# A change to a kernel

A Trainium2 kernel in Tile for eight cores. Each change is traced through the code before it is run; then its result is given, and at the end why.

## The reference

~~~python
import math
import jax, jax.numpy as jnp
from jax import lax
import numpy as np
D_MODEL = 1024
BATCH = 1
SEQ = 256
DEPTH = 2
HEAD_DIM = 64
V_DIM = 2 * HEAD_DIM
ATTN_W = D_MODEL // 2
N_HEADS = ATTN_W // V_DIM
QK_W = N_HEADS * 2 * HEAD_DIM
CONV_W = D_MODEL // 2
CONV_K = 3
N_CONV_GROUPS = 8
D_FF = (((8 * D_MODEL) // 3 + 255) // 256) * 256
NUM_BUCKETS = 32
MAX_EXACT = NUM_BUCKETS // 2
MAX_DISTANCE = 128
Q_BLOCK = 128
NORM_EPS = 1e-6
SUBLN_EPS = 1e-5
COL_SIZES = (QK_W, QK_W, ATTN_W, CONV_W, CONV_W, CONV_W, D_MODEL, D_MODEL)
IN_COLS = sum(COL_SIZES)
kernel_name = "hybrid_diffattn_shortconv_macaron"
def rmsnorm(x, g, eps=NORM_EPS):
    xf = x.astype(jnp.float32)
    y = xf * lax.rsqrt(jnp.mean(xf * xf, axis=-1, keepdims=True) + eps)
    return (y * g.astype(jnp.float32)).astype(x.dtype)
def swiglu(h, w_gate, w_up, w_down):
    return (jax.nn.silu(h @ w_gate) * (h @ w_up)) @ w_down
def t5_causal_bucket(dist):
    n = jnp.maximum(dist, 0)
    is_small = n < MAX_EXACT
    nf = jnp.maximum(n, MAX_EXACT).astype(jnp.float32)
    large = MAX_EXACT + (jnp.log(nf / MAX_EXACT) / math.log(MAX_DISTANCE / MAX_EXACT)
                         * (NUM_BUCKETS - MAX_EXACT)).astype(jnp.int32)
    large = jnp.minimum(large, NUM_BUCKETS - 1)
    return jnp.where(is_small, n, large)
def diff_attention(q1, q2, k1, k2, v, rel_bias, lam):
    T = q1.shape[2]
    n_blocks = T // Q_BLOCK
    k_pos = jnp.arange(T, dtype=jnp.int32)
    def one_block(i):
        start = i * Q_BLOCK
        q1b = lax.dynamic_slice_in_dim(q1, start, Q_BLOCK, axis=2)
        q2b = lax.dynamic_slice_in_dim(q2, start, Q_BLOCK, axis=2)
        q_pos = start + jnp.arange(Q_BLOCK, dtype=jnp.int32)
        dist = q_pos[:, None] - k_pos[None, :]
        bias = jnp.transpose(rel_bias.astype(jnp.float32)[t5_causal_bucket(dist)], (2, 0, 1))
        visible = dist >= 0
        s1 = jnp.einsum('bhqd,bhkd->bhqk', q1b, k1).astype(jnp.float32) + bias
        s2 = jnp.einsum('bhqd,bhkd->bhqk', q2b, k2).astype(jnp.float32) + bias
        p1 = jax.nn.softmax(jnp.where(visible, s1, -jnp.inf), axis=-1)
        p2 = jax.nn.softmax(jnp.where(visible, s2, -jnp.inf), axis=-1)
        p = (p1 - lam * p2).astype(v.dtype)
        return jnp.einsum('bhqk,bhkd->bhqd', p, v)
    out = lax.map(one_block, jnp.arange(n_blocks, dtype=jnp.int32))
    nb, b, h, qb, dv = out.shape
    return jnp.transpose(out, (1, 0, 3, 2, 4)).reshape(b, nb * qb, h, dv)
def causal_depthwise_conv(u, w):
    c = u.shape[-1]
    return lax.conv_general_dilated(
        u, w[:, None, :].astype(u.dtype), window_strides=(1,), padding=[(CONV_K - 1, 0)],
        dimension_numbers=('NWC', 'WIO', 'NWC'), feature_group_count=c)
def setup_float32(seed: int = 0) -> dict:
    key = jax.random.key(0)
    ks = jax.random.split(key, 24)
    nrm = lambda k, shape, fan_in, s=1.0: jax.random.normal(k, shape, jnp.float32) * (s * fan_in ** -0.5)
    gain = lambda k, shape: 1.0 + 0.05 * jax.random.normal(k, shape, jnp.float32)
    return {
        "x": jax.random.normal(ks[0], (BATCH, SEQ, D_MODEL), jnp.float32),
        "norm_ffn1_g": gain(ks[1], (DEPTH, D_MODEL)),
        "ffn1_w_gate": nrm(ks[2], (DEPTH, D_MODEL, D_FF), D_MODEL),
        "ffn1_w_up": nrm(ks[3], (DEPTH, D_MODEL, D_FF), D_MODEL),
        "ffn1_w_down": nrm(ks[4], (DEPTH, D_FF, D_MODEL), D_FF),
        "norm_mix_g": gain(ks[5], (DEPTH, D_MODEL)),
        "w_in": nrm(ks[6], (DEPTH, D_MODEL, IN_COLS), D_MODEL),
        "lambda_q1": 0.1 * jax.random.normal(ks[7], (DEPTH, HEAD_DIM), jnp.float32),
        "lambda_k1": 0.1 * jax.random.normal(ks[8], (DEPTH, HEAD_DIM), jnp.float32),
        "lambda_q2": 0.1 * jax.random.normal(ks[9], (DEPTH, HEAD_DIM), jnp.float32),
        "lambda_k2": 0.1 * jax.random.normal(ks[10], (DEPTH, HEAD_DIM), jnp.float32),
        "subln_g": gain(ks[11], (DEPTH, V_DIM)),
        "rel_bias": 0.5 * jax.random.normal(ks[12], (NUM_BUCKETS, N_HEADS), jnp.float32),
        "conv_w": nrm(ks[13], (DEPTH, CONV_K, CONV_W), CONV_K),
        "w_branch_attn": nrm(ks[14], (DEPTH, ATTN_W, D_MODEL), ATTN_W),
        "w_branch_conv": nrm(ks[15], (DEPTH, CONV_W, D_MODEL), CONV_W),
        "w_out": nrm(ks[16], (DEPTH, D_MODEL, D_MODEL), D_MODEL),
        "norm_ffn2_g": gain(ks[17], (DEPTH, D_MODEL)),
        "ffn2_w_gate": nrm(ks[18], (DEPTH, D_MODEL, D_FF), D_MODEL),
        "ffn2_w_up": nrm(ks[19], (DEPTH, D_MODEL, D_FF), D_MODEL),
        "ffn2_w_down": nrm(ks[20], (DEPTH, D_FF, D_MODEL), D_FF),
        "final_g": gain(ks[21], (D_MODEL,)),
    }
def reference_float32(x, norm_ffn1_g, ffn1_w_gate, ffn1_w_up, ffn1_w_down, norm_mix_g, w_in,
              lambda_q1, lambda_k1, lambda_q2, lambda_k2, subln_g, rel_bias, conv_w,
              w_branch_attn, w_branch_conv, w_out, norm_ffn2_g, ffn2_w_gate, ffn2_w_up,
              ffn2_w_down, final_g):
    B, T, _ = x.shape
    split_idx = list(np.cumsum(COL_SIZES)[:-1])
    q_scale = HEAD_DIM ** -0.5
    for l in range(DEPTH):
        lambda_init = 0.8 - 0.6 * math.exp(-0.3 * l)
        x = x + 0.5 * swiglu(rmsnorm(x, norm_ffn1_g[l]), ffn1_w_gate[l], ffn1_w_up[l], ffn1_w_down[l])
        h = rmsnorm(x, norm_mix_g[l])
        proj = h @ w_in[l]
        q, k, v, c_b, c_c, c_u, g_attn, g_conv = jnp.split(proj, split_idx, axis=-1)
        q = (q * q_scale).reshape(B, T, N_HEADS, 2, HEAD_DIM)
        k = k.reshape(B, T, N_HEADS, 2, HEAD_DIM)
        to_bhtd = lambda a: jnp.transpose(a, (0, 2, 1, 3))
        q1, q2 = to_bhtd(q[..., 0, :]), to_bhtd(q[..., 1, :])
        k1, k2 = to_bhtd(k[..., 0, :]), to_bhtd(k[..., 1, :])
        vh = to_bhtd(v.reshape(B, T, N_HEADS, V_DIM))
        lam = (jnp.exp(jnp.sum(lambda_q1[l].astype(jnp.float32) * lambda_k1[l].astype(jnp.float32)))
               - jnp.exp(jnp.sum(lambda_q2[l].astype(jnp.float32) * lambda_k2[l].astype(jnp.float32)))
               + lambda_init)
        attn = diff_attention(q1, q2, k1, k2, vh, rel_bias, lam)
        attn = rmsnorm(attn, subln_g[l], SUBLN_EPS) * (1.0 - lambda_init)
        y_attn = attn.reshape(B, T, ATTN_W) @ w_branch_attn[l]
        y_conv = (c_b * causal_depthwise_conv(c_c * c_u, conv_w[l])) @ w_branch_conv[l]
        merged = jax.nn.sigmoid(g_attn) * y_attn + jax.nn.sigmoid(g_conv) * y_conv
        x = x + merged @ w_out[l]
        x = x + 0.5 * swiglu(rmsnorm(x, norm_ffn2_g[l]), ffn2_w_gate[l], ffn2_w_up[l], ffn2_w_down[l])
    return rmsnorm(x, final_g)
_drawn_inputs = setup_float32
def setup_float32(seed=0):
    import zlib
    import numpy as np
    out = dict(_drawn_inputs(seed))
    spreads = {}
    factors = {'lambda_q2': 5.733}
    for name, (base, spread) in spreads.items():
        noise = np.random.default_rng([zlib.crc32(name.encode()), seed]).standard_normal(out[name].shape)
        drawn = base * np.exp(spread * noise) if base else spread * noise
        out[name] = __import__('jax').numpy.asarray(drawn.astype(out[name].dtype))
    for name, factor in factors.items():
        out[name] = (out[name] * factor).astype(out[name].dtype)
    return out
def setup_inputs():
    return {k: jnp.asarray(v).astype(jnp.bfloat16) for k, v in setup_float32(0).items()}
def reference(**inputs):
    out = reference_float32(**{k: v.astype(jnp.float32) for k, v in inputs.items()})
    return jax.tree.map(lambda v: v.astype(jnp.bfloat16), out)
~~~

## The kernel

This version passes the check below. Parts that the changes do not touch are left out, as marked.

~~~python
import contextlib
import math
import re
import ml_dtypes
import numpy as np
import concourse.bass as bass
from concourse import mybir
BF = mybir.dt.bfloat16
F32 = mybir.dt.float32
ACT = mybir.ActivationFunctionType
ALU = mybir.AluOpType
AX = mybir.AxisListType
ET = mybir.EngineType
GROUPS = [list(range(8))]
ALL = ("core_a", "core_b", "hbm")
DEPTH = 2
NEG = -30000.0
PEHZ = 1950.0
PASS = 128 / PEHZ
LEAD = 2.5
FILL = 0.5
WSTEP = 256
GSTEP = 1
DQ = 4
GATES = None
TUNE = None
def input_shard_spec():
    spec = {"rel_bias": (None, ("core_a", "core_b")),
            "conv_w": (None, None, ALL), "w_out": (None, ALL, None), "final_g": (ALL,)}
    for n in ("ffn1", "ffn2"):
        spec[n + "_w_gate"] = (None, None, ALL)
        spec[n + "_w_up"] = (None, None, ALL)
        spec[n + "_w_down"] = (None, ALL, None)
    for n in ("norm_mix_g", "norm_ffn2_g"):
        spec[n] = (None, ALL)
    for n in ("w_branch_attn", "w_branch_conv"):
        spec[n] = (None, None, ALL)
    return spec
def bucket(n):
    if n < 16:
        return n
    v = 16 + int(np.float32(np.log(np.float32(n) / np.float32(16))) / np.float32(math.log(8.0)) * np.float32(16))
    return min(v, 31)
class PT:
    def __init__(self, kind):
        self.kind, self.n, self.phys, self.left = "f", {"f": 512, "h": 256, "q": 128}[kind], None, 0
    def __getitem__(self, ix):
        return self.phys[:, 0:self.n][ix]
class Plan:
    LAT = 0.17
    def __init__(self, psum):
        self.ops, self.last_w, self.readers, self.psum, self.lead, self.gates = [], {}, {}, psum, 0.0, {}
    def op(self, eng, dur, fn, r=(), w=(), bias=0.0, lat=0.0, dma=0.0, after=(), t0=0.0, prio=0.0):
        o = dict(i=len(self.ops), eng=eng, dur=dur, fn=fn, bias=bias + self.lead, lat=lat, dma=dma, t0=t0, prio=prio, deps=set(), ps=[], alloc=[])
        key = lambda x: re.sub(r"_\d+$", "", x) if isinstance(x, str) else id(x)
        for x in r:
            k = key(x)
            assert k in self.last_w, x
            o["deps"].add(self.last_w[k])
            self.readers.setdefault(k, []).append(o["i"])
        for x in w:
            k = key(x)
            if k in self.last_w:
                o["deps"].add(self.last_w[k])
            for q in self.readers.get(k, ()):
                o["deps"].add(q)
            if isinstance(x, PT) and k not in self.last_w:
                o["alloc"].append(x)
            self.last_w[k], self.readers[k] = o["i"], []
        for x in list(r) + [x for x in w if x not in r]:
            if isinstance(x, PT):
                o["ps"].append(x)
                x.left += 1
        for a in after:
            o["deps"].add(a)
        o["deps"].discard(o["i"])
        self.ops.append(o)
        return o["i"]
    def sends(self):
        return [o["i"] for o in self.ops if o["eng"] == "POOL" and o["dma"] > 0.3 and o["deps"]]
    def solve(self):
# ... lines 82 to 88 left out
        def full(o):
            return o["dur"] + o["lat"] + o["dma"]
# ... lines 91 to 113 left out
        while left:
            best = None
            for e in engs:
                for i in pend[e]:
                    o = ops[i]
                    s = max(etime[e], ready_at[i])
                    if o["alloc"]:
# ... lines 121 to 130 left out
                        if not ok:
                            continue
                    cand = (round(max(s, 0), 2), -o["prio"] if o["prio"] else -(tail[i] + o["bias"]), i, s)
                    if best is None or cand < best:
                        best = cand
# ... lines 136 to 166 left out
            for j in succ[i]:
# ... lines 168 to 170 left out
                elif oj["eng"] == o["eng"]:
                    l = 0.1
                else:
                    l = self.LAT
                ready_at[j] = max(ready_at[j], fin + l)
# ... lines 176 to 182 left out
def kernel(tc, ins, outs):
# ... lines 184 to 187 left out
    for i in range(512):
        d = 255 - i
        oh[bucket(d) if d >= 0 else 32, i] = 1.0
    cp = np.zeros((128, 704), np.float32)
    for p in range(64):
# ... lines 193 to 196 left out
    rb_dram = nc.dram_tensor("rb_scratch", [1, 512], BF)
    es = contextlib.ExitStack()
    with es:
        P = es.enter_context(tc.sbuf_pool(name="p", bufs=1))
        PS = es.enter_context(tc.psum_pool(name="ps", bufs=1))
        banks = [PS.tile([128, 512], F32, name=f"bank{i}") for i in range(8)]
        plan = Plan({"f": [(0.0, t) for t in banks[:7]]})
        fill = banks[7]
        op = plan.op
        tiles = {}
        def sb(name, shape, dt=F32):
            if name not in tiles:
                tiles[name] = P.tile(shape, dt, name=name)
            return tiles[name]
        pid_s = nc.sync.partition_id()
        pid_v = nc.vector.partition_id()
# ... lines 213 to 215 left out
        ident = sb("ident", [128, 128], BF)
        nc.gpsimd.memset(ident[:], 0.0)
        nc.gpsimd.affine_select(out=ident[:], in_=ident[:], compare_op=ALU.not_equal, fill=1.0, base=0, pattern=[[-1, 128]], channel_multiplier=1)
        ones_bf = sb("ones_bf", [128, 128], BF)
        nc.vector.memset(ones_bf[:], 1.0)
# ... lines 221 to 224 left out
        def L(*keys):
            return [p for k in keys for p in parts[k]]
        def load(key, o, i, us, issue=0.45, bias=0.0, r=(), big=True, eng="SP", t0=0.0, prio=0.0):
            def fn():
                ins_ = {"SP": nc.sync, "ACT": nc.scalar, "POOL": nc.gpsimd}[eng].dma_start(out=o, in_=i)
                if big:
                    g = gate.get(q)
                    if g is not None:
                        tc.add_manual_dep(ins_.ins, made[g].ins.name,
                                          mybir.DependencyInfo(mybir.DependencyClass.Sync, mybir.DependencyReason.DATA), reason="pace")
                return ins_
            ks = parts.setdefault(key, [])
            ks.append(f"{key}.{len(ks)}")
            after = [loads[-DQ]] if big and len(loads) >= FREE_LOADS else []
            q = op(eng, issue, fn, r=r, w=(ks[-1],), lat=1.3, dma=us, after=after, bias=bias, t0=t0, prio=1000.0 - len(loads) if big else prio)
            if big:
                loads.append(q)
        FREE_LOADS = 18
# ... lines 243 to 252 left out
        for l in range(DEPTH):
            for n in ("ffn1", "ffn2"):
# ... lines 255 to 257 left out
                wgu[n, l] = P.tile([128, 8, 704], BF, name=f"wgu_{n}{l}")
                wdn[n, l] = P.tile([128, 3, 1024], BF, name=f"wdn_{n}{l}")
            win[l] = P.tile([128, 8, 832], BF, name=f"win{l}")
            wba[l] = P.tile([128, 4, 128], BF, name=f"wba{l}")
            wbc[l] = P.tile([128, 4, 128], BF, name=f"wbc{l}")
            wo[l] = P.tile([128, 1024], BF, name=f"wo{l}")
        def load_gu(n, l, part, step):
            d = ins[n + ("_w_gate" if part == 0 else "_w_up")][l].rearrange("(k p) n -> p k n", p=128)
            for k in range(0, 8, step):
                load(f"W{n}{l}{part}", wgu[n, l][:, k:k + step, part * 352:part * 352 + 352], d[:, k:k + step, :], 0.275 * step)
        def load_dn(n, l, parts_=2):
            d = ins[n + "_w_down"][l]
            for k in range(2):
                for c in range(0, 1024, 1024 // parts_):
                    load(f"W{n}{l}2", wdn[n, l][:, k, c:c + 1024 // parts_], d[k * 128:k * 128 + 128, c:c + 1024 // parts_], 0.78 / parts_)
            for c in range(0, 1024, 1024 // parts_):
                load(f"W{n}{l}2", wdn[n, l][0:96, 2, c:c + 1024 // parts_], d[256:352, c:c + 1024 // parts_], 0.6 / parts_)
        def load_mix(l):
            t = win[l]
            w = ins["w_in"][l].rearrange("(k p) n -> p k n", p=128)
            cs, cg = pid_s * 64, pid_s * 128
            for key, c0, n, base in (("Wk", 128, 128, hs + 512), ("Wq", 0, 128, hs), ("Wv", 256, 128, hs + 1024),
                                     ("Wc", 384, 64, cs + 2048), ("Wc", 448, 64, cs + 1536), ("Wu", 512, 64, cs + 2560),
                                     ("Wg", 576, 128, cg + 3072), ("Wg", 704, 128, cg + 4096)):
                step = WSTEP // n
                for k in range(0, 8, step):
                    load(f"{key}{l}", t[:, k:k + step, c0:c0 + n], w[:, k:k + step, bass.ds(base, n)], 1.46 * step * n / 1024)
            load(f"Wbc{l}", wbc[l][:], ins["w_branch_conv"][l].rearrange("(q a) n -> q a n", a=4), 0.4)
            wa = ins["w_branch_attn"][l].rearrange("(k p) n -> p k n", p=128)
# ... lines 287 to 294 left out
        A = dict(big=False, eng="ACT", issue=0.7)
        B = dict(big=False, eng="POOL", issue=0.8)
        load("rowsA", rowsA[:], ins["norm_ffn1_g"].rearrange("l (k p) -> (l k) p", p=128), 0.05, **A)
        op("POOL", 0.7, lambda: None, w=("ident.0",), prio=2000.0)
        op("POOL", 2.7, lambda: None, w=("library",), prio=1900.0)
        parts["ident"] = ["ident.0"]
        load("x0", xin[:, 0, :], xd[:, 0, :], 0.8)
# ... lines 302 to 321 left out
        c8, eps = sb("c8", [128, 1], BF), math.sqrt(128 * 1e-5)
        nc.vector.memset(c8[:], 0.0)
        nc.vector.memset(c8[0:1, :], float(bf(eps)))
        nc.vector.memset(c8[32:33, :], eps - float(bf(eps)))
        qbd, z, blank = {}, {}, []
        for b in range(2):
            qbd[b] = sb(f"qbd{b}", [128, 128], BF)
            blank += [qbd[b], sb(f"pTs{b}", [128, b + 1, 128], BF)]
        for l in range(DEPTH):
            for b in range(2):
                z[l, b] = sb(f"z{l}{b}", [128, 130], BF)
                blank.append(z[l, b])
        def blanks():
            for t in blank:
                nc.gpsimd.memset(t[:], 0.0)
        op("POOL", 1.25, blanks, w=[t.name for t in blank], t0=8.0)
        gT = sb("gT", [128, 16])
        gB = sb("gB", [128, 13])
        g1 = sb("g1", [128, 1])
        pt = PT("q")
        op("PE", 0.1, lambda: nc.tensor.matmul(pt[:, 0:16], rowsA[:], ident[0:16, 0:16], start=True, stop=True), r=L("rowsA", "ident"), w=(pt,), bias=100)
        op("DVE", 0.1, lambda: nc.vector.tensor_copy(gT[:], pt[:, 0:16]), r=(pt,), w=("gT",))
        op("DVE", 0.1, lambda: nc.vector.tensor_copy(g1[:], gT[:, bass.ds(pid_v + 8, 1)]), r=("gT",), w=("g1",), bias=-30, t0=13.0)
        pt2 = PT("q")
        op("PE", 0.1, lambda: nc.tensor.matmul(pt2[:, 0:13], rowsB[:], ident[0:13, 0:13], start=True, stop=True), r=L("rowsB", "ident"), w=(pt2,), t0=11.0)
        op("DVE", 0.1, lambda: nc.vector.tensor_copy(gB[:], pt2[:, 0:13]), r=(pt2,), w=("gB",))
        gh = sb("gh", [128, 2])
        sg = sb("sg", [128, 2])
        def misc():
            nc.vector.tensor_scalar(gh[:], gB[:, 2:4], 0.5, None, op0=ALU.mult)
            for l in range(DEPTH):
                nc.vector.tensor_scalar(sg[:, l:l + 1], gB[:, 5 + l:6 + l], (0.2 + 0.6 * math.exp(-0.3 * l)) * math.sqrt(128), None, op0=ALU.mult)
        op("DVE", 0.3, misc, r=("gB",), w=("gh", "sg"), bias=-20)
        cwd = sb("cwd", [128, DEPTH, 3, 128], BF)
        for l in range(DEPTH):
            for t in range(3):
                op("DVE", 0.14, lambda l=l, t=t, c=7 + 3 * l + t: nc.vector.tensor_scalar(cwd[:, l, t, :], ident[:], gB[:, c:c + 1], None, op0=ALU.mult),
                   r=["gB"] + L("ident"), w=(f"cwd.{l}{t}",), bias=-20, t0=40.0 * l)
        GAIN = [None, gB[:, 0:1], gB[:, 2:3], g1[:], gB[:, 1:2], gB[:, 3:4], gB[:, 4:5]]
        GSC = [None, gB[:, 0:1], gh[:, 0:1], g1[:], gB[:, 1:2], gh[:, 1:2], gB[:, 4:5]]
        rvec = sb("rvec", [1, 512], BF)
        pr = PT("f")
        op("PE", 0.45, lambda: nc.tensor.matmul(pr[0:1, :], rbs[:], ohs, start=True, stop=True), r=L("rbs", "cpk"), w=(pr,), t0=10.5)
        op("ACT", 0.5, lambda: nc.scalar.copy(rvec[:], pr[0:1, :]), r=(pr,), w=("rvec",), bias=-5)
        load("rbd", rb_dram[:], rvec[:], 0.02, r=("rvec",), big=False)
        biasm = []
        for b in range(2):
            nk = 128 * (b + 1)
            t = sb(f"biasm{b}", [128, nk], BF)
            src = rb_dram[0:1, bass.ds(192 - b * 128 - js, 1)]
            src = bass.AP(src.tensor, src.offset, [[0, 2], [1, 64], [1, nk]])
            load(f"biasm{b}", t[:], src, 0.3, r=L("rbd"), big=False)
            biasm.append(t)
        lpr, lsm, lex, nlam, coef = sb("lpr", [1, 4, 64]), sb("lsm", [1, 4]), sb("lex", [1, 4]), sb("nlam", [1, 2]), sb("coef", [128, 2])
        op("DVE", 0.35, lambda: nc.vector.tensor_tensor(lpr[:], lamv[:, 0:2, :, :].rearrange("o a l d -> o (a l) d"),
                                                        lamv[:, 2:4, :, :].rearrange("o a l d -> o (a l) d"), op=ALU.mult), r=L("lamv"), w=("lpr",), bias=-10, t0=14.0)
        op("DVE", 0.35, lambda: nc.vector.tensor_reduce(lsm[:], lpr[:], axis=AX.X, op=ALU.add), r=("lpr",), w=("lsm",), bias=-10)
        op("ACT", 0.1, lambda: nc.scalar.activation(lex[:], lsm[:], ACT.Exp), r=("lsm", "table"), w=("lex",), bias=-10)
        op("DVE", 0.07, lambda: nc.vector.tensor_tensor(nlam[:], lex[:, 2:4], lex[:, 0:2], op=ALU.subtract), r=("lex",), w=("nlam",), bias=-10)
        pl = PT("q")
        op("PE", 0.1, lambda: nc.tensor.matmul(pl[:, 0:2], ones8[0:1, :], nlam[:], start=True, stop=True), r=("nlam",), w=(pl,), bias=-10)
        def coefs():
            for l in range(DEPTH):
                nc.vector.tensor_scalar(coef[:, l:l + 1], pl[:, l:l + 1], -(0.8 - 0.6 * math.exp(-0.3 * l)), None, op0=ALU.add)
            nc.vector.memset(coef[0:64, :], 1.0)
        op("DVE", 0.3, coefs, r=(pl,), w=("coef",), bias=-10)
        shared, sem = [], {}
        def rbuf(shape, dt, name):
            t = P.tile(shape, dt, name=name)
            shared.append(t)
            return t
        def srows(name):
            t = rbuf([128, 128], F32, name)
            nc.vector.memset(t[:], 0.0)
            return t
        XB, SB, RB, MB, CB = {}, {}, {}, {}, {}
        for l in range(DEPTH):
            for b in range(2):
                for s in ("f1", "mx", "f2"):
                    if (s, l) != ("f1", 0):
                        XB[s, l, b] = rbuf([128, 8, 128], BF, f"X{s}{l}{b}")
# ... lines 403 to 406 left out
        for b in range(2):
            XB["fin", 2, b] = rbuf([128, 8, 128], BF, f"Xfin{b}")
            SB["fin", 2, b] = srows(f"Sfin{b}")
        def send(dst, src, src_key, us, bias=0.0, rows=128, **kw):
            def fn():
                s = sem[id(dst)]
                inc = cc.remote_dma_broadcast_einops(dst[0:rows], src, remote_sem=s, **kw)
                cc.wait_inc(s, inc, acquire=[dst[:]])
            op("POOL", 0.08, fn, r=(src_key,), w=(dst.name,), lat=0.75, dma=us, bias=bias)
        nt = nc.tensor
        xres = {}
        ORDER = [("f1", 0), ("mx", 0), ("f2", 0), ("f1", 1), ("mx", 1), ("f2", 1), ("fin", 2)]
        def mm(cols, ps, out_, lhs, rhs, r, step=2, wk=None):
            n = len(lhs)
            base = r
            for k0 in range(0, n, step):
                if wk is not None:
                    ks = parts[wk]
                    r = list(base) + sorted({ks[k * len(ks) // n] for k in range(k0, min(n, k0 + step))})
                def fn(k0=k0):
                    for k in range(k0, min(n, k0 + step)):
                        nt.matmul(out_(), lhs[k], rhs[k], start=(k == 0), stop=(k == n - 1))
                op("PE", min(step, n - k0) * cols / PEHZ, fn, r=r, w=(ps,))
        def rstd(s, l, b, mul):
            key = f"col{b}"
            col, mc = sb(key, [128, 1]), sb(f"mc{b}", [128, 1])
            f = mul ** -2
            if (s, l) == ("f1", 0):
                op("DVE", 0.07, lambda: nc.vector.tensor_scalar(mc[:], mc[:], f / 1024, f * 1e-6, op0=ALU.mult, op1=ALU.add), r=(f"mc{b}",), w=(f"mc{b}",))
            else:
                ps, st = PT("q"), SB[s, l, b]
                op("PE", 0.1, lambda: nt.matmul(ps[:, 0:1], st[:], ones8[:, 0:1], start=True, stop=True), r=(st.name,), w=(ps,))
                op("DVE", 0.07, lambda: nc.vector.tensor_scalar(mc[:], ps[:, 0:1], f / 1024, f * 1e-6, op0=ALU.mult, op1=ALU.add), r=(ps,), w=(f"mc{b}",))
            op("POOL", 0.5, lambda: nc.gpsimd.tensor_tensor(col[:], mc[:], mhalf[:], op=ALU.pow), r=(f"mc{b}",), w=(key,))
            return col, key
        def prescale(step, b):
            xg, xr = sb(f"xg{b}", [128, 128]), xres[b]
            op("ACT", 0.29, lambda: nc.scalar.activation(xg[:], xr[:], ACT.Copy, scale=GAIN[step]),
               r=(xr.name, "gB" if step != 3 else "g1"), w=(f"xg{b}",), bias=-2)
        def reduce_publish(step, b):
            s, l = ORDER[step - 1]
            s2, l2 = ORDER[step]
            scale = 0.5 if s == "mx" else 1.0
            R = RB[s, l, b]
            ps, p2 = PT("q"), PT("q")
            mm(128, ps, lambda: ps[:], [R[:, k, :] for k in range(8)], [ident[:]] * 8, (R.name,), step=8)
            xm, xg, old = sb(f"xm{b}", [128, 128], BF), sb(f"xg{b}", [128, 128]), xres[b]
            nx = sb(f"xres{b}{step % 2}", [128, 128])
            op("DVE", 0.26, lambda: nc.vector.scalar_tensor_tensor(xm[:], ps[:], GSC[step], xg[:], op0=ALU.mult, op1=ALU.add),
               r=(ps, xg.name, "gh"), w=(xm.name,))
            send(XB[s2, l2, b], xm[:], xm.name, 0.73, repeat="R p f -> S p R f")
            op("DVE", 0.2, lambda: nc.vector.scalar_tensor_tensor(nx[:], ps[:], scale, old[:], op0=ALU.mult, op1=ALU.add),
               r=(ps, old.name), w=(nx.name,))
            xres[b] = nx
            sq, st = sb(f"sq{b}", [128, 128], BF), sb(f"st{b}", [1, 128])
            op("ACT", 0.2, lambda: nc.scalar.activation(sq[:], nx[:], ACT.Square), r=(nx.name,), w=(sq.name,))
            op("PE", PASS, lambda: nt.matmul(p2[:], ones_bf[:], sq[:], start=True, stop=True), r=(sq.name,), w=(p2,))
            op("DVE", 0.2, lambda: nc.vector.tensor_copy(st[:], p2[0:1, :]), r=(p2,), w=(st.name,))
            send(SB[s2, l2, b], st[:], st.name, 0.02, rows=8, repeat="R p f -> S (R p) f")
            if step < 6:
                prescale(step + 1, b)
        def out_partial(s, l, b, lhs, rhs, rkeys):
            y = sb(f"y{b}", [128, 8, 128], BF)
            nk = len(lhs)
            banks_ = [(c0, c1, eng, PT("f")) for c0, c1, eng in ((0, 512, "ACT"), (512, 768, "DVE"), (768, 1024, "ACT"))]
            for ks in ([range(nk)] if nk == 1 else [range(nk - 1), range(nk - 1, nk)]):
                for c0, c1, eng, ps in banks_:
                    for k in ks:
                        op("PE", (c1 - c0) / PEHZ, lambda ps=ps, c0=c0, c1=c1, k=k: nt.matmul(
                            ps[:, 0:c1 - c0], lhs[k], rhs(k, c0, c1), start=(k == 0), stop=(k == nk - 1)), r=[rkeys[k]] + rkeys[nk:], w=(ps,))
            for c0, c1, eng, ps in banks_:
                def ev(ps=ps, c0=c0, c1=c1, eng=eng):
                    v = ps[:, 0:c1 - c0].rearrange("p (m t) -> p m t", t=128)
                    return (nc.scalar.copy if eng == "ACT" else nc.vector.tensor_copy)(y[:, c0 // 128:c1 // 128, :], v)
                op(eng, 0.48 if c1 - c0 == 512 else (0.33 if eng == "DVE" else 0.26), ev, r=(ps,), w=(f"y{b}.{c0 // 128}",))
            R = RB[s, l, b]
            def fn():
                sm = sem[id(R)]
                inc = cc.remote_dma_broadcast_einops(R[:], y[:], remote_sem=sm, rearrange="R p S f -> S p R f")
                cc.wait_inc(sm, inc, acquire=[R[:]])
            op("POOL", 0.08, fn, r=[f"y{b}.{m}" for m in (0, 4, 6)], w=(R.name,), lat=0.75, dma=0.73)
        for n_, t_ in ((5, 0.3), (3, 3.0)):
            warm = PT("f")
            def warmup(warm=warm, n_=n_):
                for k in range(n_):
                    nt.matmul(warm[:], ones_bf[:], wmov, start=True, stop=True)
            op("PE", n_ * 0.4, warmup, w=(warm,), t0=t_, bias=50)
        def first_x(b):
            X = sb(f"Xf0{b}", [128, 8, 128], BF)
            mc = sb(f"mc{b}", [128, 1])
            junk = sb(f"y{b}", [128, 8, 128], BF)[:].rearrange("p m t -> p (m t)")
            xb = xin[:, b, :]
            for hf in range(2):
                ps = PT("f")
                def tr(ps=ps, hf=hf):
                    for k in range(4):
                        kk = hf * 4 + k
                        nt.matmul(ps[:, k * 128:(k + 1) * 128], xb[:, kk * 128:(kk + 1) * 128], ident[:], start=True, stop=True)
                def ev(ps=ps, hf=hf):
                    g = gT[:, hf * 4:hf * 4 + 4].unsqueeze(2).to_broadcast([128, 4, 128])
                    nc.vector.tensor_tensor(X[:, hf * 4:hf * 4 + 4, :], ps[:].rearrange("p (k t) -> p k t", k=4), g, op=ALU.mult)
                def ev_act(ps=ps, hf=hf):
                    for k in range(4):
                        nc.scalar.activation(X[:, hf * 4 + k, :], ps[:, k * 128:(k + 1) * 128], ACT.Copy, scale=gT[:, hf * 4 + k:hf * 4 + k + 1])
                op("PE", 0.4, tr, r=L(f"x{b}", "ident"), w=(ps,))
                if b == 0 and hf == 1:
                    op("ACT", 0.85, ev_act, r=(ps, "gT"), w=(f"Xf0{b}.{hf}",), bias=40)
                else:
                    op("DVE", 0.6, ev, r=(ps, "gT"), w=(f"Xf0{b}.{hf}",))
            op("ACT", 1.0, lambda: nc.scalar.activation(junk, xb, ACT.Square, accum_out=mc[:]), r=L(f"x{b}"), w=(f"y{b}.0", f"y{b}.4", f"y{b}.6", f"mc{b}"))
            p2, xr = PT("q"), sb(f"xres{b}0", [128, 128])
            op("PE", 0.1, lambda: nt.matmul(p2[:], xow[:, b, :], ident[:], start=True, stop=True), r=L("xow", "ident"), w=(p2,), t0=9.5)
            op("ACT", 0.2, lambda: nc.scalar.copy(xr[:], p2[:]), r=(p2,), w=(xr.name,))
            xres[b] = xr
            prescale(1, b)
            return X, [f"Xf0{b}.0", f"Xf0{b}.1"]
        def ffn(n, s, l, b):
            if (s, l) == ("f1", 0):
                X, xk = first_x(b)
            else:
                X = XB[s, l, b]
                xk = [X.name]
            w, wd = wgu[n, l], wdn[n, l]
            col, ck = rstd(s, l, b, 0.5)
            pg = PT("f")
            mm(352, pg, lambda: pg[:, 0:352], [X[:, k, :] for k in range(8)], [w[:, k, 0:352] for k in range(8)], xk, step=1, wk=f"W{n}{l}0")
            th, t1, t2 = sb(f"th{b}", [128, 352]), sb(f"t1{b}", [128, 352]), sb(f"t2{b}", [128, 352])
            hid, hT = sb(f"hid{b}", [128, 352], BF), sb(f"hT{b}", [128, 3, 128], BF)
            op("ACT", 0.44, lambda: nc.scalar.activation(th[:], pg[:, 0:352], ACT.Tanh, scale=col[:]), r=(pg, ck, "table"), w=(th.name,))
            op("DVE", 0.37, lambda: nc.vector.tensor_scalar(t1[:], th[:], col[:], col[:], op0=ALU.mult, op1=ALU.add), r=(th.name, ck), w=(t1.name,))
            op("DVE", 0.43, lambda: nc.vector.tensor_tensor(t2[:], pg[:, 0:352], t1[:], op=ALU.mult), r=(pg, t1.name), w=(t2.name,))
            for c, (c0, c1) in enumerate(((0, 128), (128, 256), (256, 352))):
                pu, pt, cn = PT("q"), PT("q"), c1 - c0
                mm(cn, pu, lambda pu=pu, cn=cn: pu[:, 0:cn], [X[:, k, :] for k in range(8)],
                   [w[:, k, 352 + c0:352 + c1] for k in range(8)], xk, step=4, wk=f"W{n}{l}1")
                op("DVE", 0.25, lambda pu=pu, cn=cn, c0=c0, c1=c1: nc.vector.scalar_tensor_tensor(
                    hid[:, c0:c1], pu[:, 0:cn], col[:], t2[:, c0:c1], op0=ALU.mult, op1=ALU.mult), r=(pu, ck, t2.name), w=(f"hid{b}.{c}",))
                op("PE", PASS, lambda pt=pt, cn=cn, c0=c0, c1=c1: nt.matmul(pt[0:cn, :], hid[:, c0:c1], ident[:], start=True, stop=True),
                   r=(f"hid{b}.{c}",), w=(pt,))
                op("ACT", 0.16, lambda pt=pt, cn=cn, c=c: nc.scalar.copy(hT[0:cn, c, :], pt[0:cn, :]), r=(pt,), w=(f"hT{b}.{c}",))
            kp = (128, 128, 96)
            out_partial(s, l, b, [hT[0:kp[k], k, :] for k in range(3)], lambda k, c0, c1: wd[0:kp[k], k, c0:c1],
                        [f"hT{b}.{c}" for c in range(3)] + L(f"W{n}{l}2"))
        def mix(l, b):
            s = "mx"
            X = XB[s, l, b]
            w = win[l]
            xk = [X.name]
            col, ck = rstd(s, l, b, 1.0)
            rdg, row, r2 = sb(f"rdg{b}", [128, 128], BF), sb(f"row{b}", [128, 128]), sb(f"r2{b}", [64, 128])
            prow = PT("q")
            op("ACT", 0.29, lambda: nc.scalar.activation(rdg[:], ident[:], ACT.Copy, scale=col[:]), r=(ck,), w=(rdg.name,))
            op("PE", PASS, lambda: nt.matmul(prow[:], ones_bf[:], rdg[:], start=True, stop=True), r=(rdg.name,), w=(prow,))
            op("ACT", 0.16, lambda: nc.scalar.copy(row[:], prow[:]), r=(prow,), w=(row.name,))
            op("ACT", 0.16, lambda: nc.scalar.activation(r2[:], prow[0:64, :], ACT.Square), r=(prow,), w=(r2.name,), bias=-2)
            def proj(c0, c1, wk, more=()):
                ps = PT("q")
                mm(128, ps, lambda: ps[0:c1 - c0, :], [w[:, k, c0:c1] for k in range(8)], [X[:, k, :] for k in range(8)], xk + L(*more) + (L(wk) if wk[1] == "c" else []), step=4, wk=None if wk[1] == "c" else wk)
                return ps
            pk = proj(128, 256, f"Wk{l}")
            pq = proj(0, 128, f"Wq{l}")
            kT, v = sb(f"kT{l}{b}", [128, 128], BF), sb(f"v{l}{b}", [128, 128], BF)
            op("DVE", 0.2, lambda: nc.vector.tensor_tensor(kT[:], pk[:], row[:], op=ALU.mult), r=(pk, row.name), w=(kT.name,))
            def qs():
                for j in range(2):
                    pr_ = slice(64 * j, 64 * j + 64)
                    nc.vector.scalar_tensor_tensor(qbd[b][pr_, pr_], pq[pr_, bass.ds(jv, 64)], 0.125,
                                                   row[pr_, bass.ds(jv, 64)], op0=ALU.mult, op1=ALU.mult)
            op("DVE", 0.28, qs, r=(pq, row.name), w=(f"qbd{b}",))
            nk = 128 * (b + 1)
            pS = PT("h")
            kts = [tiles[f"kT{l}{t}"] for t in range(b + 1)]
            def scores():
                nt.matmul(pS[:, 0:nk], flip, biasm[b][:], start=True, stop=False)
                for t in range(b + 1):
                    nt.matmul(pS[:, t * 128:(t + 1) * 128], qbd[b][:], kts[t][:], start=False, stop=(t == b))
# ... lines 583 to 585 left out
            op("DVE", 0.2 + 0.13 * b, lambda: nc.vector.tensor_reduce(nmx[:], pS[:, 0:nk], axis=AX.X, op=ALU.max, negate=True), r=(pS,), w=(nmx.name,))
            op("ACT", 0.35 + 0.1 * b, lambda: nc.scalar.activation(pe[:], pS[:, 0:nk], ACT.Exp, bias=nmx[:], accum_out=rs[:]),
               r=(pS, nmx.name, "table"), w=(pe.name, rs.name))
            op("DVE", 0.07, lambda: nc.vector.reciprocal(rc[:], rs[:]), r=(rs.name,), w=(rc.name,))
            op("DVE", 0.21, lambda: nc.vector.tensor_scalar(pn[:], sel, rc[:], coef[:, l:l + 1], op0=ALU.mult, op1=ALU.mult),
               r=[rc.name, "coef"] + L("cpk"), w=(pn.name,))
            pv = PT("q")
            mm(128, pv, lambda: pv[:], [X[:, k, :] for k in range(8)], [w[:, k, 256:384] for k in range(8)], xk + L(f"Wv{l}"), step=4)
            op("ACT", 0.25, lambda: nc.scalar.activation(v[:], pv[:], ACT.Copy, scale=col[:]), r=(pv, ck), w=(v.name,))
            pT, pTs = PT("q"), tiles[f"pTs{b}"]
            def ptr():
                for t in range(b + 1):
                    nt.matmul(pT[:, t * 64:t * 64 + 64], pe[:, t * 128:(t + 1) * 128], pn[:], start=True, stop=True)
            op("PE", 0.05 * (b + 1), ptr, r=[pn.name, pe.name], w=(pT,))
            op("ACT", 0.15, lambda: nc.scalar.copy(pTs[:, :, 0:64], pT[:, 0:64 * (b + 1)].rearrange("p (t q) -> p t q", q=64)), r=(pT,), w=(pTs.name,))
            po, vs = PT("h"), [tiles[f"v{l}{t}"] for t in range(b + 1)]
            def pvmm():
                nt.matmul(po[:, 128:129], ones_bf[:], c8[:], start=True, stop=True)
                for t in range(b + 1):
                    nt.matmul(po[:, 0:128], pTs[:, t, :], vs[t][:], start=(t == 0), stop=(t == b))
# ... lines 606 to 608 left out
            op("ACT", 0.26, lambda: nc.scalar.activation(osq[:], po[:, 0:129], ACT.Square, accum_out=ss[:]), r=(po,), w=(osq.name, ss.name))
            op("ACT", 0.16, lambda: nc.scalar.copy(ob[:], po[:, 0:128]), r=(po,), w=(ob.name,), bias=-0.5)
            op("POOL", 0.5, lambda: nc.gpsimd.tensor_tensor(rst[:], ss[:], mhalf[:], op=ALU.pow), r=(ss.name,), w=(rst.name,))
            op("ACT", 0.24, lambda: nc.scalar.activation(dg[:], ident[:, 0:64], ACT.Copy, scale=rst[:]), r=(rst.name,), w=(dg.name,))
            pa = PT("q")
            op("PE", 0.05, lambda: nt.matmul(pa[:, 0:64], ob[:], dg[:], start=True, stop=True), r=(ob.name, dg.name), w=(pa,))
            op("ACT", 0.2, lambda: nc.scalar.activation(am[:], pa[:, 0:64], ACT.Copy, scale=sg[:, l:l + 1]), r=(pa, "sg"), w=(am.name,))
            send(MB[l, b], am[:], am.name, 0.36, repeat="R p f -> S p R f")
            pc = proj(384, 512, f"Wc{l}")
            pu = proj(448, 576, f"Wu{l}", [f"Wc{l}"])
            zt = z[l, b]
            tcc, tcb, cv, cm = sb(f"tcc{b}", [128, 128]), sb(f"tcb{b}", [64, 128]), None, sb(f"cm{b}", [64, 128], BF)
            op("DVE", 0.2, lambda: nc.vector.tensor_tensor(tcc[64:128, :], pc[0:64, :], r2[:], op=ALU.mult), r=(pc, r2.name), w=(tcc.name,))
            op("DVE", 0.2, lambda: nc.vector.tensor_tensor(tcb[:], pc[64:128, :], row[64:128, :], op=ALU.mult), r=(pc, row.name), w=(tcb.name,))
            op("DVE", 0.2, lambda: nc.vector.tensor_tensor(zt[0:64, 2:130], pu[64:128, :], tcc[64:128, :], op=ALU.mult), r=(pu, tcc.name), w=(zt.name,))
            zk = [zt.name]
            if b == 0:
                op("DVE", 0.07, lambda: nc.vector.tensor_copy(z[l, 1][0:64, 0:2], zt[0:64, 128:130]), r=(zt.name,), w=(f"zc{l}",), bias=-5)
            else:
                zk.append(f"zc{l}")
            pcv = PT("q")
            def conv():
                for t in range(3):
                    nt.matmul(pcv[:], cwd[:, l, t, :], zt[:, t:t + 128], start=(t == 0), stop=(t == 2))
            op("PE", 3 * PASS, conv, r=zk + [f"cwd.{l}{t}" for t in range(3)], w=(pcv,))
            op("DVE", 0.2, lambda: nc.vector.tensor_tensor(cm[:], pcv[0:64, :], tcb[:], op=ALU.mult), r=(pcv, tcb.name), w=(cm.name,))
            send(CB[l, b], cm[:], cm.name, 0.36, repeat="R (p a) f -> S (R p) a f", sizes={"a": 4})
            pg = PT("h")
            for g in range(2):
                mm(128, pg, lambda g=g: pg[:, g * 128:(g + 1) * 128], [w[:, k, 576 + g * 128:704 + g * 128] for k in range(8)],
                   [X[:, k, :] for k in range(8)], xk + L(f"Wg{l}"), step=4)
            gg, gt = sb(f"gg{b}", [128, 2, 128]), sb(f"gt{b}", [128, 2, 128])
            op("DVE", 0.34, lambda: nc.vector.tensor_tensor(gg[:], pg[:].rearrange("p (m t) -> p m t", m=2),
                                                            row[:].unsqueeze(1).to_broadcast([128, 2, 128]), op=ALU.mult), r=(pg, row.name), w=(gg.name,))
            op("ACT", 0.31, lambda: nc.scalar.activation(gt[:], gg[:], ACT.Tanh, scale=0.5), r=(gg.name, "table"), w=(gt.name,))
            pyc, pya = PT("q"), PT("q")
            C, M_ = CB[l, b], MB[l, b]
            M = M_[:].rearrange("p (h j) q -> p h (j q)", j=2)
            mm(128, pyc, lambda: pyc[:], [wbc[l][:, h, :] for h in range(4)], [C[:, h, :] for h in range(4)], [C.name] + L(f"Wbc{l}"), step=4)
            mm(128, pya, lambda: pya[:], [wba[l][:, h, :] for h in range(4)], [M[:, h, :] for h in range(4)], [M_.name] + L(f"Wba{l}"), step=4)
            mc_, ma, mg = sb(f"mmc{b}", [128, 128]), sb(f"mma{b}", [128, 128]), sb(f"mg{b}", [128, 128], BF)
            op("DVE", 0.2, lambda: nc.vector.scalar_tensor_tensor(mc_[:], gt[:, 1, :], 1.0, pyc[:], op0=ALU.add, op1=ALU.mult), r=(gt.name, pyc), w=(mc_.name,))
            op("DVE", 0.2, lambda: nc.vector.scalar_tensor_tensor(ma[:], gt[:, 0, :], 1.0, pya[:], op0=ALU.add, op1=ALU.mult), r=(gt.name, pya), w=(ma.name,))
            op("DVE", 0.2, lambda: nc.vector.tensor_tensor(mg[:], ma[:], mc_[:], op=ALU.add), r=(ma.name, mc_.name), w=(mg.name,))
            out_partial(s, l, b, [mg[:]], lambda k, c0, c1: wo[l][:, c0:c1], [mg.name] + L(f"Wo{l}"))
        def finish(b):
            X = XB["fin", 2, b]
            col, ck = rstd("fin", 2, b, 1.0)
            ot = sb(f"y{b}", [128, 8, 128], BF)[:].rearrange("p m t -> p (m t)")
            for hf in range(2):
                ps = PT("f")
                def tr(ps=ps, hf=hf):
                    for k in range(4):
                        nt.matmul(ps[:, k * 128:(k + 1) * 128], X[:, hf * 4 + k, :], ident[:], start=True, stop=True)
                op("PE", 4 * PASS, tr, r=(X.name,), w=(ps,))
                sl = slice(hf * 512, hf * 512 + 512)
                if hf == 0:
                    op("ACT", 0.48, lambda ps=ps, sl=sl: nc.scalar.activation(ot[:, sl], ps[:], ACT.Copy, scale=col[:]), r=(ps, ck), w=(f"ot{b}.{hf}",))
                else:
                    op("DVE", 0.6, lambda ps=ps, sl=sl: nc.vector.tensor_scalar(ot[:, sl], ps[:], col[:], None, op0=ALU.mult), r=(ps, ck), w=(f"ot{b}.{hf}",))
                q, e = ("SP", nc.sync) if hf == 0 else ("ACT", nc.scalar)
                op(q, 0.4, lambda sl=sl, e=e: e.dma_start(out=out[0, b * 128:(b + 1) * 128, sl], in_=ot[:, sl]), r=(f"ot{b}.{hf}",), w=(f"out{b}{hf}",), lat=1.5, dma=0.4)
        NEXT = [("ffn2", 0), ("ffn1", 1), ("mix", 1), ("ffn2", 1)]
        for step, (s, l) in enumerate(ORDER[:-1]):
            if step < len(NEXT):
                n, l2 = NEXT[step]
                if n == "mix":
                    load_mix(l2)
                else:
                    load_gu(n, l2, 0, GSTEP)
                    load_gu(n, l2, 1, GSTEP)
                    load_dn(n, l2)
            for b in range(2):
                plan.lead = LEAD * (1 - b)
                if s == "mx":
                    mix(l, b)
                else:
                    ffn("ffn1" if s == "f1" else "ffn2", s, l, b)
                reduce_publish(step + 1, b)
            plan.lead = 0.0
        for b in range(2):
            finish(b)
        if GATES is None:
            plan.solve()
            sends = sorted(plan.start[i] for i in plan.sends())
            gates = [sum(t < plan.start[q] for t in sends) if n >= FREE_LOADS else 0 for n, q in enumerate(loads)]
        else:
            gates = GATES
        for n, q in enumerate(loads[FREE_LOADS:]):
            plan.ops[q]["deps"].discard(loads[n + FREE_LOADS - DQ])
        plan.gates = {q: g for q, g in zip(loads, gates) if g}
        if TUNE is not None:
            for o, x in zip(plan.ops, TUNE):
                o["bias"] += x
        order = plan.solve()
        for q, g in plan.gates.items():
# ... lines 705 to 719 left out
~~~

## The check

Each version is built for the chip and then run in the instruction-level simulator with its race detector on. The run must end, and the outputs must be finite and agree with the reference within bounds. A version can fail by a data race, a semaphore race, a deadlock, NaN or inf, wrong values, a read of memory that it has not written, or a refusal by the build. The simulator fills memory that was never written with NaN and refuses most reads of bytes that still belong to an earlier tile. Tile gives a tile its slot at its first write; tiles of one tag take their slots in the order in which the code first writes them, while other ready work may be reordered; a deadlock over slots is found when the kernel is built.

## Change 1, to the kernel above

~~~diff
--- before.py
+++ after.py
@@ -346,19 +346,22 @@
         op("PE", 0.1, lambda: nc.tensor.matmul(pt2[:, 0:13], rowsB[:], ident[0:13, 0:13], start=True, stop=True), r=L("rowsB", "ident"), w=(pt2,), t0=11.0)
         op("DVE", 0.1, lambda: nc.vector.tensor_copy(gB[:], pt2[:, 0:13]), r=(pt2,), w=("gB",))
         gh = sb("gh", [128, 2])
+        gd, g1d = sb("gd", [128, 13]), sb("g1d", [128, 1])
         sg = sb("sg", [128, 2])
         def misc():
             nc.vector.tensor_scalar(gh[:], gB[:, 2:4], 0.5, None, op0=ALU.mult)
+            nc.vector.tensor_scalar(gd[:], gB[:], 2.0, None, op0=ALU.mult)
             for l in range(DEPTH):
                 nc.vector.tensor_scalar(sg[:, l:l + 1], gB[:, 5 + l:6 + l], (0.2 + 0.6 * math.exp(-0.3 * l)) * math.sqrt(128), None, op0=ALU.mult)
         op("DVE", 0.3, misc, r=("gB",), w=("gh", "sg"), bias=-20)
+        op("DVE", 0.07, lambda: nc.vector.tensor_scalar(g1d[:], g1[:], 2.0, None, op0=ALU.mult), r=("g1",), w=("g1d",), bias=-30)
         cwd = sb("cwd", [128, DEPTH, 3, 128], BF)
         for l in range(DEPTH):
             for t in range(3):
                 op("DVE", 0.14, lambda l=l, t=t, c=7 + 3 * l + t: nc.vector.tensor_scalar(cwd[:, l, t, :], ident[:], gB[:, c:c + 1], None, op0=ALU.mult),
                    r=["gB"] + L("ident"), w=(f"cwd.{l}{t}",), bias=-20, t0=40.0 * l)
         GAIN = [None, gB[:, 0:1], gB[:, 2:3], g1[:], gB[:, 1:2], gB[:, 3:4], gB[:, 4:5]]
-        GSC = [None, gB[:, 0:1], gh[:, 0:1], g1[:], gB[:, 1:2], gh[:, 1:2], gB[:, 4:5]]
+        GSC = [None, gd[:, 0:1], gh[:, 0:1], g1d[:], gd[:, 1:2], gh[:, 1:2], gd[:, 4:5]]
         rvec = sb("rvec", [1, 512], BF)
         pr = PT("f")
         op("PE", 0.45, lambda: nc.tensor.matmul(pr[0:1, :], rbs[:], ohs, start=True, stop=True), r=L("rbs", "cpk"), w=(pr,), t0=10.5)
@@ -441,19 +444,19 @@
             return col, key
         def prescale(step, b):
             xg, xr = sb(f"xg{b}", [128, 128]), xres[b]
-            op("ACT", 0.29, lambda: nc.scalar.activation(xg[:], xr[:], ACT.Copy, scale=GAIN[step]),
+            op("POOL", 0.41, lambda: nc.gpsimd.tensor_scalar(xg[:], xr[:], GAIN[step], None, op0=ALU.mult),
                r=(xr.name, "gB" if step != 3 else "g1"), w=(f"xg{b}",), bias=-2)
         def reduce_publish(step, b):
             s, l = ORDER[step - 1]
             s2, l2 = ORDER[step]
-            scale = 0.5 if s == "mx" else 1.0
+            scale = 0.5 if s == "mx" else 2.0
             R = RB[s, l, b]
             ps, p2 = PT("q"), PT("q")
             mm(128, ps, lambda: ps[:], [R[:, k, :] for k in range(8)], [ident[:]] * 8, (R.name,), step=8)
             xm, xg, old = sb(f"xm{b}", [128, 128], BF), sb(f"xg{b}", [128, 128]), xres[b]
             nx = sb(f"xres{b}{step % 2}", [128, 128])
             op("DVE", 0.26, lambda: nc.vector.scalar_tensor_tensor(xm[:], ps[:], GSC[step], xg[:], op0=ALU.mult, op1=ALU.add),
-               r=(ps, xg.name, "gh"), w=(xm.name,))
+               r=(ps, xg.name, "gh", "g1d"), w=(xm.name,))
             send(XB[s2, l2, b], xm[:], xm.name, 0.73, repeat="R p f -> S p R f")
             op("DVE", 0.2, lambda: nc.vector.scalar_tensor_tensor(nx[:], ps[:], scale, old[:], op0=ALU.mult, op1=ALU.add),
                r=(ps, old.name), w=(nx.name,))
@@ -528,19 +531,20 @@
                 xk = [X.name]
             w, wd = wgu[n, l], wdn[n, l]
             col, ck = rstd(s, l, b, 0.5)
+            mc, r2c = tiles[f"mc{b}"], sb(f"r2c{b}", [128, 1])
+            op("DVE", 0.07, lambda: nc.vector.reciprocal(r2c[:], mc[:]), r=(f"mc{b}",), w=(f"r2c{b}",))
             pg = PT("f")
             mm(352, pg, lambda: pg[:, 0:352], [X[:, k, :] for k in range(8)], [w[:, k, 0:352] for k in range(8)], xk, step=1, wk=f"W{n}{l}0")
-            th, t1, t2 = sb(f"th{b}", [128, 352]), sb(f"t1{b}", [128, 352]), sb(f"t2{b}", [128, 352])
+            th, t2 = sb(f"th{b}", [128, 352]), sb(f"t2{b}", [128, 352])
             hid, hT = sb(f"hid{b}", [128, 352], BF), sb(f"hT{b}", [128, 3, 128], BF)
             op("ACT", 0.44, lambda: nc.scalar.activation(th[:], pg[:, 0:352], ACT.Tanh, scale=col[:]), r=(pg, ck, "table"), w=(th.name,))
-            op("DVE", 0.37, lambda: nc.vector.tensor_scalar(t1[:], th[:], col[:], col[:], op0=ALU.mult, op1=ALU.add), r=(th.name, ck), w=(t1.name,))
-            op("DVE", 0.43, lambda: nc.vector.tensor_tensor(t2[:], pg[:, 0:352], t1[:], op=ALU.mult), r=(pg, t1.name), w=(t2.name,))
+            op("DVE", 0.43, lambda: nc.vector.scalar_tensor_tensor(t2[:], th[:], 1.0, pg[:, 0:352], op0=ALU.add, op1=ALU.mult), r=(pg, th.name), w=(t2.name,))
             for c, (c0, c1) in enumerate(((0, 128), (128, 256), (256, 352))):
                 pu, pt, cn = PT("q"), PT("q"), c1 - c0
                 mm(cn, pu, lambda pu=pu, cn=cn: pu[:, 0:cn], [X[:, k, :] for k in range(8)],
                    [w[:, k, 352 + c0:352 + c1] for k in range(8)], xk, step=4, wk=f"W{n}{l}1")
                 op("DVE", 0.25, lambda pu=pu, cn=cn, c0=c0, c1=c1: nc.vector.scalar_tensor_tensor(
-                    hid[:, c0:c1], pu[:, 0:cn], col[:], t2[:, c0:c1], op0=ALU.mult, op1=ALU.mult), r=(pu, ck, t2.name), w=(f"hid{b}.{c}",))
+                    hid[:, c0:c1], pu[:, 0:cn], r2c[:], t2[:, c0:c1], op0=ALU.mult, op1=ALU.mult), r=(pu, f"r2c{b}", t2.name), w=(f"hid{b}.{c}",))
                 op("PE", PASS, lambda pt=pt, cn=cn, c0=c0, c1=c1: nt.matmul(pt[0:cn, :], hid[:, c0:c1], ident[:], start=True, stop=True),
                    r=(f"hid{b}.{c}",), w=(pt,))
                 op("ACT", 0.16, lambda pt=pt, cn=cn, c=c: nc.scalar.copy(hT[0:cn, c, :], pt[0:cn, :]), r=(pt,), w=(f"hT{b}.{c}",))
~~~

### Trace

1. The diff, hunk by hunk.
 - Setup hunk: new SBUF tiles `gd` [128, 13] and `g1d` [128, 1]. `misc` gains `gd = 2 * gB`, and a new DVE op writes `g1d = 2 * g1`.
 - Same hunk: `GSC` entries 1, 3, 4 and 6 move to `gd[:, 0:1]`, `g1d[:]`, `gd[:, 1:2]` and `gd[:, 4:5]`; entries 2 and 5 keep `gh`.
 - `prescale`: `xg{b}` is written by `nc.gpsimd.tensor_scalar` in place of an ACT Copy.
 - `reduce_publish`: for non-"mx" steps `scale` goes from 1.0 to 2.0, and the `xm` op also names "g1d" as read.
 - `ffn`: new tile `r2c{b}` [128, 1] holds `reciprocal(mc)`. `t1` and its op disappear, `t2` becomes one `scalar_tensor_tensor`, and `hid` scales by `r2c` in place of `col`. No PSUM bank or semaphore argument changes.

2. Who writes `gd` and `g1d` before the first read? `misc` writes `gd` in the op declared `w=("gh", "sg")`, and the first reader, the `xm` op, declares "gh", so the plan puts it after `misc`. `g1d` is written with `w=("g1d",)` and `r=("g1",)`; `g1` is written by the earlier `tensor_copy(g1[:], ...)`. The assert `k in self.last_w` holds for "g1d" because that op is traced before any `reduce_publish`. The column indices fit: `gd` has 13 columns and the largest used is 4. Both tiles are real, so Tile also sees the accesses. Closed.

3. Is the new GpSimd operation legal? `tensor_scalar(xg[:], xr[:], GAIN[step], ...)` reads `xres{b}0` or `xres{b}{step % 2}`, both fp32 SBUF, and a [128, 1] gain in `gB` or `g1`, also SBUF. Its output `xg{b}` is SBUF. The Trainium skill's PSUM page bars GpSimd from PSUM, and no operand here is in PSUM. The gain was read as a per-partition scalar before as well, so the product has the same meaning. The first call, `prescale(1, b)`, reads `xr` after ACT's copy out of `p2`; later calls read `nx` after DVE.

4. Can moving `prescale` to POOL hang or disturb the gates? `sends()` selects POOL ops with `o["dma"] > 0.3`; `prescale` has dma 0.0, so the count of gating sends is unchanged. Its inputs are the local `nx` and a gain, and its consumer is the next `xm` op, which declares `xg.name`. The plan therefore places it before that read, and the next write of `xg{b}` waits for the reader recorded in `readers`. No dependency points from a send back to a later `prescale` of the same step. Parts of `solve` and the emission loop are left out; the printed dependencies form no cycle.

5. Where does `r2c` get its bytes? `mc` is `tiles[f"mc{b}"]`. On (f1, 0) `first_x` creates it and fills it through `accum_out=mc[:]`, and `rstd` then rewrites it in place. On later steps `rstd` writes it from `ps[:, 0:1]`. The reciprocal is traced after `rstd` with `r=(f"mc{b}",)`, so it reads the finished value. The next rewrite, in the following `mix`, `ffn` or `finish`, is a later writer of that key and depends on this reader. The value is positive because of the added `f * 1e-6`, so no division by zero arises.

6. Are the fused DVE operations legal? `t2` takes `th` (SBUF) and `pg[:, 0:352]` (PSUM), one PSUM input. `hid` takes `pu` (PSUM), `r2c` (a pointer scalar in SBUF) and `t2` (SBUF), again one PSUM tensor. Shapes are [128, 352] and [128, 128] or [128, 96]. All operands start at partition 0. PSUM release also stays covered, since `t2` still reads `pg` under its PT key. SBUF shrinks: two fp32 tiles of 352 columns go, and the new ones are small.

7. Now the arithmetic of `hid`. Let r be the reciprocal rms. `rstd(s, l, b, 0.5)` sets `f = mul ** -2` = 4, so `mc` = 4(mean + 1e-6) = 4 / r². The tanh form of silu in the starting code requires `col` = `mc` to the power -1/2 = r/2.
 - Before: `t1` = col(th + 1), `t2` = pg · col · (th + 1), `hid` = pu · col · t2 = pu · pg · col² · (1 + th).
 - After: `t2` = (th + 1) · pg, `hid` = pu · (1 / mc) · t2 = pu · pg · (r² / 4) · (1 + th).
 Since 1 / mc = col², the two `hid` values are equal. With G = r·pg, U = r·pu and th = tanh(G/2), silu(G) = G(1 + th)/2, so both versions hold 0.5 · U · silu(G). The factor 0.5 of the reference is already inside `hid`.

8. Do the doubled scales then compensate for anything? `out_partial` receives `hT`, the transpose of `hid`, with `wd` unscaled, and its evacuations are plain copies into `y`. The reduction in `reduce_publish` multiplies eight blocks by `ident`. So `ps` holds 0.5 · swiglu, just as before. A hidden factor of one half would have to come from `hid`, `hT`, `y` or `ident`, and no changed line introduces one. The doubling has nothing to cancel.

9. Follow one token block through the steps.
 - Step 1, (f1, 0): `scale` = 2.0 gives `nx = 2 * ps + old` = x + swiglu, where the reference has x + 0.5 · swiglu. `xm` = gd · ps + xg = 2·g·ps + g·x, the same doubled residual, published to all cores.
 - Step 2, mx: `scale` = 0.5 and `gh` = g/2, unchanged. The half compensates for `(gt + 1)` standing for twice the sigmoid, so this step is consistent.
 - Step 3, (f2, 0): `g1d` and 2.0, doubled again.
 - Step 4, (f1, 1): `gd[:, 1:2]` and 2.0, doubled.
 - Step 5, mx: unchanged.
 - Step 6, (f2, 1): `gd[:, 4:5]` and 2.0, doubled; `finish` receives it.
 The sums of squares come from `nx`, so they agree with the published `xm`. The state is self-consistent, but every FFN residual has twice its intended weight.

10. Could the final normalisation hide it? It removes a common scale of x, whereas here only the FFN part grows relative to the input and the mixer output. With unit-variance projections, silu(G)·U has a standard deviation near 0.6, so each 0.5 · swiglu is about 0.3 against a residual near 1. Four such extra terms, which also feed the later blocks, move outputs by tens of percent. That is far beyond bf16 rounding, and nothing overflows: values stay finite.

11. Weighing the findings. The ordering, legality, memory and gate questions closed on the printed dependencies. The one fault is certain on every schedule: `hid` keeps the factor `1 / mc` = `col²`, while `scale` and `GSC` are doubled as though that factor had been halved. The forecast is that the run ends with finite outputs that differ from the reference by more than the bounds.

Verdict before the run: it gives wrong values (chance of passing: 4 in 100).

### Result

The version gave wrong values.

~~~text
AssertionError: relative error 4.901866e-01 > 2e-2
assert 0.4901866196113363 < 0.02
~~~

## Trying a fix

Steps 7 to 9 found it: `hid` is unchanged in value, while `scale` and `GSC` double it. That accounts for the relative error 4.901866e-01 against 2e-2. The repair must restore weight one; removing the doubling does so without another operation for a half in `r2c`.

~~~diff
--- before.py
+++ after.py
@@ -347,13 +347,10 @@
         op("DVE", 0.1, lambda: nc.vector.tensor_copy(gB[:], pt2[:, 0:13]), r=(pt2,), w=("gB",))
         gh = sb("gh", [128, 2])
-        gd, g1d = sb("gd", [128, 13]), sb("g1d", [128, 1])
         sg = sb("sg", [128, 2])
         def misc():
             nc.vector.tensor_scalar(gh[:], gB[:, 2:4], 0.5, None, op0=ALU.mult)
-            nc.vector.tensor_scalar(gd[:], gB[:], 2.0, None, op0=ALU.mult)
             for l in range(DEPTH):
                 nc.vector.tensor_scalar(sg[:, l:l + 1], gB[:, 5 + l:6 + l], (0.2 + 0.6 * math.exp(-0.3 * l)) * math.sqrt(128), None, op0=ALU.mult)
         op("DVE", 0.3, misc, r=("gB",), w=("gh", "sg"), bias=-20)
-        op("DVE", 0.07, lambda: nc.vector.tensor_scalar(g1d[:], g1[:], 2.0, None, op0=ALU.mult), r=("g1",), w=("g1d",), bias=-30)
         cwd = sb("cwd", [128, DEPTH, 3, 128], BF)
         for l in range(DEPTH):
@@ -362,5 +359,5 @@
                    r=["gB"] + L("ident"), w=(f"cwd.{l}{t}",), bias=-20, t0=40.0 * l)
         GAIN = [None, gB[:, 0:1], gB[:, 2:3], g1[:], gB[:, 1:2], gB[:, 3:4], gB[:, 4:5]]
-        GSC = [None, gd[:, 0:1], gh[:, 0:1], g1d[:], gd[:, 1:2], gh[:, 1:2], gd[:, 4:5]]
+        GSC = [None, gB[:, 0:1], gh[:, 0:1], g1[:], gB[:, 1:2], gh[:, 1:2], gB[:, 4:5]]
         rvec = sb("rvec", [1, 512], BF)
         pr = PT("f")
@@ -450,5 +447,5 @@
             s, l = ORDER[step - 1]
             s2, l2 = ORDER[step]
-            scale = 0.5 if s == "mx" else 2.0
+            scale = 0.5 if s == "mx" else 1.0
             R = RB[s, l, b]
             ps, p2 = PT("q"), PT("q")
@@ -457,5 +454,5 @@
             nx = sb(f"xres{b}{step % 2}", [128, 128])
             op("DVE", 0.26, lambda: nc.vector.scalar_tensor_tensor(xm[:], ps[:], GSC[step], xg[:], op0=ALU.mult, op1=ALU.add),
-               r=(ps, xg.name, "gh", "g1d"), w=(xm.name,))
+               r=(ps, xg.name, "gh"), w=(xm.name,))
             send(XB[s2, l2, b], xm[:], xm.name, 0.73, repeat="R p f -> S p R f")
             op("DVE", 0.2, lambda: nc.vector.scalar_tensor_tensor(nx[:], ps[:], scale, old[:], op0=ALU.mult, op1=ALU.add),
~~~

With `scale` 1.0 and the plain gains, `nx` and `xm` both add `ps`, which already holds 0.5 · swiglu, so the values match the reference again. The fused `t2`, the reciprocal and the POOL `prescale` stay. The `xm` op reads `g1` after `xg`, whose write declared it. Removing two operations shifts the planned order, and a race in the new order remains possible but unlikely. Chance of passing: 93 in 100.

The patched version passed the check.

The run confirms that the values are back within the bounds and that this schedule raised no race; the patched version was not run on a chip. The patch cures the fault and gives up only the doubled scales: `t1` stays gone, and `r2c` and the POOL `prescale` stay. Of the "two operations" removed, only the write of `g1d` was an op of the plan; the other was an instruction inside `misc`. No hunk was tested alone.

## Why change 1 failed

The deciding rule comes from the reference and the code: the factor 0.5 of an FFN residual must enter exactly once, and nothing later may cancel it. Before the change, the two factors of `col` in `hid` supplied it, and the unit `scale` with the plain gains carried it on unaltered. Squaring the scale inside `r2c` moves that half and does not remove it, so the doubled `scale` and gains cancel it. A chip would compute the same wrong residual, since the fault is in the instructions' operands.

The trace in hindsight. Steps 7 to 9 decided it, and they hold. Step 10's "tens of percent" agrees with the size of the reported error; its spread near 0.6 was an estimate.

Step 4 leaned partly on unseen lines of `solve`; the patched version leaves the POOL `prescale` and the `r2c` ops in place and passed in the simulator, which settles those doubts there only. The trace named no second fault, and the run showed none.

To carry over. When a change regroups scale factors across fused operations, multiply out the whole product before and after, including constants hidden in a helper such as `f = mul ** -2`, before accepting a compensating factor downstream.
